# A change to a kernel

A Trainium2 kernel in raw Bass. Each change is traced through the code before it is run; then its result is given, and at the end why.

## The inputs

From the reference program:

~~~python
D_MODEL = 2048
BATCH = 1
SEQ = 512
DEPTH = 1
DEC_BATCH = 8
DEC_SEQ = 1
PAST_LEN = 512
PAGE_SIZE = 128
ATTN_WIDTH = D_MODEL // 2
POOL_WIDTH = D_MODEL - ATTN_WIDTH
N_HEADS = 8
HEAD_DIM = ATTN_WIDTH // N_HEADS // 2
N_QK_HEADS = 2 * N_HEADS
V_DIM = 2 * HEAD_DIM
POOL_WINDOWS = (2, 4, 8, 16)
N_POOL_GROUPS = len(POOL_WINDOWS)
POOL_GROUP = POOL_WIDTH // N_POOL_GROUPS
POOL_STATE = max(POOL_WINDOWS) - 1
PROJ_WIDTH = 3 * ATTN_WIDTH + POOL_WIDTH
D_FF = -(-(8 * D_MODEL) // (3 * 256)) * 256
PLE_DIM = 256
ROPE_THETA = 10000.0
Q_BLOCK = 128
EPS = 1e-6
kernel_name = "hybrid_diffattn_multiscale_pool_decoder_step"
_drawn_inputs = setup_inputs
def setup_inputs(seed: int = 0) -> dict:
    key = jax.random.key(seed)
    ks = jax.random.split(key, 32)
    f = jnp.float32
    n_pages = PAST_LEN // PAGE_SIZE
    n_used = DEC_BATCH * n_pages
    n_pool = n_used + n_used // 4
    nrm = lambda i, shape, s: jax.random.normal(ks[i], shape, f) * s
    page_table = jax.random.permutation(ks[7], n_pool)[:n_used].reshape(DEC_BATCH, n_pages).astype(jnp.int32)
    return {
        "x_prompt": nrm(0, (BATCH, SEQ, D_MODEL), 1.0),
        "x_sample": nrm(1, (DEC_BATCH, DEC_SEQ, D_MODEL), 1.0),
        "p_prompt": nrm(2, (DEPTH, BATCH, SEQ, PLE_DIM), 1.0),
        "p_sample": nrm(3, (DEPTH, DEC_BATCH, DEC_SEQ, PLE_DIM), 1.0),
        "cache_k": nrm(4, (DEPTH, n_pool, PAGE_SIZE, N_QK_HEADS, HEAD_DIM), 1.0),
        "cache_v": nrm(5, (DEPTH, n_pool, PAGE_SIZE, N_HEADS, V_DIM), 1.0),
        "state_pool": nrm(6, (DEPTH, DEC_BATCH, POOL_STATE, POOL_WIDTH), 1.0),
        "page_table": page_table,
        "g_mix": 1.0 + nrm(8, (DEPTH, D_MODEL), 0.02),
        "w_in": nrm(9, (DEPTH, D_MODEL, PROJ_WIDTH), D_MODEL ** -0.5),
        "w_out": nrm(10, (DEPTH, D_MODEL, D_MODEL), D_MODEL ** -0.5),
        "lambda_q1": nrm(11, (DEPTH, HEAD_DIM), 0.1),
        "lambda_k1": nrm(12, (DEPTH, HEAD_DIM), 0.1),
        "lambda_q2": nrm(13, (DEPTH, HEAD_DIM), 0.1),
        "lambda_k2": nrm(14, (DEPTH, HEAD_DIM), 0.1),
        "g_sub": 1.0 + nrm(15, (DEPTH, V_DIM), 0.02),
        "w_pool": nrm(16, (DEPTH, N_POOL_GROUPS, POOL_GROUP, POOL_GROUP), POOL_GROUP ** -0.5),
        "pool_scale": 1.0 + nrm(17, (DEPTH, POOL_WIDTH), 0.02),
        "g_ffn": 1.0 + nrm(18, (DEPTH, D_MODEL), 0.02),
        "w_gate_up": nrm(19, (DEPTH, D_MODEL, 2 * D_FF), D_MODEL ** -0.5),
        "w_down": nrm(20, (DEPTH, D_FF, D_MODEL), D_FF ** -0.5),
        "g_ple": 1.0 + nrm(21, (DEPTH, D_MODEL), 0.02),
        "w_ple_gate": nrm(22, (DEPTH, D_MODEL, D_MODEL), D_MODEL ** -0.5),
        "w_ple_proj": nrm(23, (DEPTH, PLE_DIM, D_MODEL), PLE_DIM ** -0.5),
        "g_final": 1.0 + nrm(24, (D_MODEL,), 0.02),
    }
def setup_inputs(seed=0):
    import zlib
    import numpy as np
    out = dict(_drawn_inputs(seed))
    spreads = {}
    factors = {'g_mix': 2.839,
     'lambda_k2': 3.322,
     'g_sub': 6.166,
     'pool_scale': 5.886,
     'g_ffn': 4.995,
     'g_ple': 8.0,
     'g_final': 2.827}
    for name, (base, spread) in spreads.items():
        noise = np.random.default_rng([zlib.crc32(name.encode()), seed]).standard_normal(out[name].shape)
        drawn = base * np.exp(spread * noise) if base else spread * noise
        out[name] = __import__('jax').numpy.asarray(drawn.astype(out[name].dtype))
    for name, factor in factors.items():
        out[name] = (out[name] * factor).astype(out[name].dtype)
    return out
~~~

## The kernel

This version passes the check below. Parts that the changes do not touch are left out, as marked.

~~~python
from contextlib import ExitStack
import numpy as np
import concourse.bass as bass
from concourse import mybir
ALU = mybir.AluOpType
ACT = mybir.ActivationFunctionType
AX = mybir.AxisListType
F32 = mybir.dt.float32
F32R = mybir.dt.float32r
I32 = mybir.dt.int32
ds = bass.ds
P = 128
D = 2048
SEQ = 512
NB = 8
T = SEQ + NB
HT = T // 2
KD = D // P
NH = 8
HD = 64
AW = NH * P
PW = D - AW
PT = PW // P
WINDOWS = (2, 4, 8, 16)
PS = max(WINDOWS) - 1
DFF = 5632
PLE = 256
PAST = 512
PAGE = 128
NPG = PAST // PAGE
EPS = 1e-6
LAM0 = 0.8 - 0.6
SCALE = HD ** -0.5
BIG = 1e30
SL = 16 * P
FF = DFF // P
# ... lines 37 to 44 stand in the diff
OUT_N = 4 * NH
FFN_N = OUT_N + KD
PLE_N = FFN_N
SLABS = PLE_N + KD
MIXED = PT - 2
OUT_T = 4 * NH + MIXED
FFN_T = OUT_T + KD
PLE_T = FFN_T
RAW_PAIRS = NS // 2
RAW_SLABS = RAW_PAIRS + ND
A11, S1, S2, A12, S3, S4, A22 = range(7)
PLACE = (0, 1, 2, 3, 0, 1, 2)
CELL = (0, 1, 4, 2, 5, 3, 6)
FORMED = {7: 0, 8: 1, 9: 2, 10: 3, 11: 4, 12: 5, 13: 6}
def tile_of(column):
    return column // 2 + HK * (column % 2)
C_ID, C_MASK, C_ONE, C_INV = 0, 128, 256, 384
C_WIN = C_INV + PT * 16
C_SEL = C_WIN + PT * 4
C_PAIR = C_SEL + len(WINDOWS) * NB
C_SGN = C_PAIR + NH
C_EPS = C_SGN + 2
C_SELX = C_EPS + 1
C_ALL = C_SELX + 2 * NH
V_MIX, V_FFN, V_PLE, V_FINAL, V_POOL, V_SUB = 0, 16, 32, 48, 64, 72
V_ALL = 73
LEAD = 6
def k_slab(h):
    return NH + 3 * h
def v_slab(h):
    return NH + 3 * h + 1
def u_slab(h):
    return NH + 3 * h + 2
def turn(i):
    return i + 2 * sum(i >= u_slab(g) for g in (2, 4, 6))
def pool_turn(t):
    return turn(u_slab(2 * (t // 2 + 1))) - 2 + t % 2
MAILS = [(name, g) for g in range(NH) for name in
         (("v", "k", "t0", "s", "w", "pv0", "t1", "pv1", "t2", "x", "t3", "o") if g < NH - 1 else
          ("v", "k", "t0", "s", "new", "w", "pv0", "t1", "pv1", "t2", "x", "t3", "coef", "norm", "o"))]
MAIL = {key: i for i, key in enumerate(MAILS)}
def constants():
    c = np.zeros((P, C_ALL), np.float32)
    c[:, C_ID:C_ID + P] = np.eye(P, dtype=np.float32)
    c[:, C_MASK:C_MASK + P] = np.where(np.arange(P)[None, :] <= np.arange(P)[:, None], 0.0, BIG)
    c[:, C_ONE:C_ONE + P] = 1.0
    for t in range(PT):
        win = WINDOWS[t * len(WINDOWS) // PT]
        c[:, C_INV + 16 * t:C_INV + 16 * (t + 1)] = 1.0 / np.minimum(np.arange(16) + 1, win)
        c[:, C_WIN + 4 * t:C_WIN + 4 * t + 4] = [win >= 4, win >= 8, win >= 16, 1.0 / win]
    for g, win in enumerate(WINDOWS):
        for b in range(NB):
            c[b * PS + PS - (win - 1):(b + 1) * PS, C_SEL + g * NB + b] = 1.0
    for r in range(2 * NH):
        c[r, C_PAIR + r // 2] = 1.0
        c[r, C_SGN + r % 2] = 1.0
    c[:, C_EPS] = EPS
    for n in range(NPG):
        c[32 * n:32 * n + 2 * NH, C_SELX:C_SELX + 2 * NH] = np.eye(2 * NH, dtype=np.float32)
    return c
def rope_tables():
    half = HD // 2
    inv = np.float32(10000.0) ** (-np.arange(half, dtype=np.float32) / np.float32(half))
    pos = np.concatenate([np.arange(SEQ), np.full(NB, PAST)]).astype(np.float32)
    ang = (inv[:, None] * pos[None, :]).astype(np.float32)
    cos, sin = np.cos(ang), np.sin(ang)
# ... lines 111 to 117 stand in the diff
        self.slot = number % 2
        self.home = 2 if isinstance(number, int) and number == 2 else self.slot
        self.turn = number // 2 + half + (RAW_SLABS if number >= PLE_N else 0)
class Steps:
    def __init__(self, eng, sem):
        self.eng, self.sem, self.base, self.k, self.last = eng, sem, 0, 0, None
    def step(self, ins):
        self.k += 1
        ins.then_inc(self.sem, 1)
        self.last = (self.sem, self.base + self.k)
    def says(self, ins, sem, value):
        ins.then_inc(sem, 1)
        self.last = (sem, value)
    def wait(self):
        self.eng.wait_ge(*self.last)
    def loop(self, start, end, per):
        outer = self.base + self.k
        with self.eng.Fori(start, end) as i:
            self.base, self.k = outer + (i - start) * per, 0
            yield i
            assert self.k == per, (self.k, per)
        self.base, self.k = outer + (end - start) * per, 0
def quarter(i):
    s, a = i % 2, i // 2
    return s, a, (slice(0, 2 * P), slice(2 * P, T))[a], (2 * P, T - 2 * P)[a]
def is_first(i):
    return isinstance(i, int) and i == 0
def halves(ap):
    return ap.rearrange("p (a b) -> p a b", a=2)
def layer(nc, x_prompt, x_sample, p_prompt, p_sample, cache_k, cache_v, state_pool, page_table,
          g_mix, w_in, w_out, lq1, lk1, lq2, lk2, g_sub, w_pool, pool_scale, g_ffn, w_gate_up,
          w_down, g_ple, w_ple_gate, w_ple_proj, g_final, const, rope,
          y_prompt, y_sample, k_prompt, v_prompt, pool_prompt, k_sample, v_sample, pool_sample):
    q_rows = nc.dram_tensor("q_rows", (NB, AW), F32, kind="Internal").ap()
    act_hd = nc.dram_tensor("act_high_rows", (FF // 2, P, 7, HT), F32, kind="Internal").ap()
    act_ld = nc.dram_tensor("act_low_rows", (FF // 2, P, 7, HT), F32, kind="Internal").ap()
    h_spill = nc.dram_tensor("h_spill", (P, KD * T), F32, kind="Internal").ap()
    w_in_v = w_in[0].rearrange("(k p) n -> p k n", p=P)
    w_out_v = w_out[0].rearrange("(k p) n -> p k n", p=P)
    w_gu_v = w_gate_up[0].rearrange("(k p) n -> p k n", p=P)
    w_dn_v = w_down[0].rearrange("(k p) n -> p k n", p=P)
    w_pg_v = w_ple_gate[0].rearrange("(k p) n -> p k n", p=P)
    w_pp_v = w_ple_proj[0].rearrange("(k p) n -> p k n", p=P)
    w_pool_v = w_pool[0].rearrange("g (k p) n -> g p k n", p=P)
    k_pages = cache_k[0].rearrange("n t h d -> n t (h d)")
    v_pages = cache_v[0].rearrange("n t h d -> n t (h d)")
    with ExitStack() as ctx:
        def sb(name, shape, dt=F32, where=ctx):
            return where.enter_context(nc.sbuf_tensor(name, shape, dt))
        def ps(name, shape):
            return ctx.enter_context(nc.psum_tensor(name, shape, F32))
        def sem(name):
            return ctx.enter_context(nc.semaphore(name))
        raw = [sb(f"raw{i}", [P, SL]) for i in range(2)]
        wh = [sb(f"w_high{i}", [P, SL], F32R) for i in range(2)]
        wl = [sb(f"w_low{i}", [P, SL], F32R) for i in range(2)]
        with ExitStack() as plain:
            x_plain = [sb(f"x_plain{i}", [P, KD, T], where=plain) for i in range(2)]
        xh = sb("x_high", [P, KD, T], F32R)
        xl = sb("x_low", [P, KD, T], F32R)
        rstd = sb("rstd", [P, T])
        sums = sb("sums", [P, 3 * (T + 16) + T])
        C = sb("constants", [P, C_ALL])
        gains = sb("gains", [P, V_ALL])
        neglam = sb("neglam", [P, 1])
        with ExitStack() as rounded:
            late_r = sb("late_rounded", [P, KD * T], F32R, where=rounded)
        late = sb("late", [P, KD * T])[:, :]
        with ExitStack() as first:
            wh.append(sb("w_high2", [P, SL], F32R, where=first))
            wl.append(sb("w_low2", [P, SL], F32R, where=first))
        keys = sb("key_pages", [P, NPG, AW])
        with ExitStack() as mixing:
            region = sb("region", [P, KD * T], where=mixing)
            with ExitStack() as early:
                k_now = sb("k_now", [P, T], where=early)
                q_now = sb("q_now", [P, T], where=early)
                v_now = sb("v_now", [P, T], where=early)
                v_nat = sb("v_nat", [P, SEQ], where=early)
                nat = sb("nat", [P, T], where=early)
# ... lines 198 to 330 left out
        S = {n: sem(n) for n in names}
# ... lines 332 to 348 left out
        def _(sp):
# ... lines 350 to 399 left out
            load_pages(0, keys, k_pages, k_landed, (S["acc_ready"], 3))
            load_k(0)
            load_v(0)
            load_mix(0)
            sp.wait_ge(S["h_spilled"], 16)
            sp.wait_ge(S["x_low"], KD)
            load_pages(0, pages_v, v_pages, v_landed)
            sp.wait_ge(S["q_stored"], 16)
            load_query(0)
            load_u(0)
            load_k(1)
            sp.wait_ge(S["multiplied"], NPG)
            load_query(1)
            load_pages(1, keys, k_pages, k_landed, (S["dotted"], NPG))
            load_v(1)
            def segment(g):
                load_u(g + 1)
                load_pages(g + 1, pages_v, v_pages, v_landed, (S["mail_ready"], MAIL["x", g] + 1))
                if g < NH - 2:
                    load_k(g + 2)
                    sp.wait_ge(S["multiplied"], NPG * (g + 2))
                    load_query(g + 2)
                    load_pages(g + 2, keys, k_pages, k_landed, (S["dotted"], NPG * (g + 2)))
                    load_v(g + 2)
                if g in (2, 4):
                    sp.wait_ge(S["acc_ready"], pool_turn(g - 1) + 1)
                    load_mix(g // 2)
            for g in range(NH - 1):
                segment(g)
            sp.wait_ge(S["dotted"], NPG * NB)
            load_mix(3)
            load(Slab(OUT_N), w_out_v[:, :, 0:P])
            def src_out(m):
                return w_out_v[:, :, ds(m * P, P)]
            load(Slab(OUT_N + 1), src_out(HK))
            load(Slab(OUT_N, 1), src_out(1))
            load(Slab(OUT_N + 1, 1), src_out(HK + 1))
            sp.wait_ge(S["o_squared"], NH)
            def quarters(x, a):
                return x.rearrange("p (g n) -> p g n", g=2)[:, :, a * 4 * T:(a + 1) * 4 * T]
            for a in range(2):
                sp.dma_start(quarters(late, a), quarters(h_spill, a)).then_inc(h_loaded[a], 16)
            sp.wait_ge(S["onew_low"], 1)
            sp.wait_ge(S["pooled_low"], PT)
            with sp.Fori(2, KD // 2) as j:
                load(Slab(OUT_N, j), src_out(j))
                load(Slab(OUT_N + 1, j), src_out(j + HK))
            def src_ffn(p, up):
                return w_gu_v[:, :, ds(up * DFF + p * P, P)]
            def store_act(t, low):
                sp.wait_ge(S["cell_low"], low)
                for rows, cell in ((act_hd, act_hc), (act_ld, act_lc)):
                    sp.dma_start(rows[ds(t, 1), :, :, :].rearrange("a p c t -> p (a c t)"), cell.bitcast(F32)).then_inc(act_stored, 16)
            def load_pair(n, odd):
                if odd:
                    places, landed = raw_odd, odd_landed
                else:
                    places, landed = [raw[0][:, :], raw[1][:, :]], raw_landed
                for i in (0, 1):
                    sp.dma_start(places[i].rearrange("p (k n) -> p k n", k=KD), src_ffn(n, i)).then_inc(landed[i], 16)
            for i in (0, 1):
                sp.wait_ge(S["w_low_done"], FFN_N - 1 + i)
                sp.dma_start(raw[i][:, :].rearrange("p (k n) -> p k n", k=KD), src_ffn(0, i)).then_inc(raw_landed[i], 16)
            sp.wait_ge(S["t_low"], 3 * (HK - 1))
            sp.wait_ge(S["t4_low"], 2)
            load_pair(1, True)
            sp.wait_ge(S["acc_free"], FFN_T)
            sp.dma_start(h_spill[:, KEPT:], late[:, KEPT:]).then_inc(S["h_saved"], 16)
            def pair_step(n, odd):
                sp.wait_ge(S["part_low"], 7 * (n + 1))
                load_pair(n + 2, odd)
            def load_down(n):
                v, odd = n - NS, n % 2
                t0, places = resident(v // 4)
                q = len(places)
                sp.wait_ge(S["part_low"], 7 * (n - 1))
                for i in (0, 1):
                    place, landed = (raw_odd[i], odd_landed[i]) if odd else (raw[i][:, :], raw_landed[i])
                    m = 2 * (v % 8) + i
                    source = w_dn_v[:, 2 * t0:2 * (t0 + q), m * P:(m + 1) * P].rearrange("p (k two) n -> p two k n", two=2)
# ... lines 480 to 486 stand in the diff
                        .then_inc(op_landed[i], 16)
            def load_wp(j):
                sp.dma_start(wp_raw.rearrange("p (k n) -> p k n", k=2), w_pp_v[:, :, ds(j * 2 * P, 2 * P)])\
                    .then_inc(S["wp_landed"], 16)
            pair_step(0, 0)
            pair_step(1, 1)
            with sp.Fori(0, NS // 2 - 2) as j:
                pair_step(2 * j + 2, 0)
                store_act(j, 2 * j + 2)
                pair_step(2 * j + 3, 1)
            def load_h(i):
                tiles = slice((5 * T, 8 * T, 10 * T)[i], (8 * T, 10 * T, KD * T)[i])
                sp.dma_start(late[:, tiles], h_spill[:, tiles]).then_inc(h_back[i], 16)
            load_down(NS)
            store_act(FF // 2 - 2, FF - 2)
            sp.wait_ge(act_stored, 32 * GROUPS[0])
            for n in range(NS + 1, ALL):
                g, early = divmod(n - NS - 1, 4)
                if early == 0 and g < len(GROUPS) and g != 1:
                    for i in range(4):
                        load_operand(g, i)
                load_down(n)
                if early == 0 and g < len(GROUPS) and g != 1:
                    for i in range(4, 7):
                        load_operand(g, i)
                if n == NS + 4:
                    for i in range(2, 5):
                        load_operand(1, i)
                    load_h(1)
                    load_operand(1, 5)
                elif n == NS + 5:
                    load_operand(1, 6)
                    load_h(2)
                if n == NS + 2:
                    store_act(FF // 2 - 1, FF)
                    sp.wait_ge(act_stored, 32 * (FF // 2))
                elif n == NS + 3:
                    load_h(0)
                    for i in range(2):
                        load_operand(1, i)
            sp.wait_ge(S["part_low"], 7 * (ALL - 1))
            for s in (0, 1):
                load(Slab(PLE_N + s), w_pg_v[:, :, s * P:(s + 1) * P])
            sp.wait_ge(S["part_low"], 7 * ALL)
            sp.dma_start(p_nat, p_prompt[0, 0].rearrange("(b p) n -> p b n", p=P)).then_inc(S["p_landed"], 16)
            sp.dma_start(ps_nat, p_sample[0].rearrange("b s n -> (b s) n")).then_inc(S["p_landed"], 16)
            load_wp(0)
            with sp.Fori(0, KD // 2 - 2) as j:
                sp.wait_ge(S["wp_low"], j + 1)
                load_wp(j + 1)
                for s in (0, 1):
                    load(Slab(PLE_N + s + 2, j), w_pg_v[:, :, ds((2 * j + s + 2) * P, P)])
            sp.wait_ge(S["wp_low"], KD // 2 - 1)
            load_wp(KD // 2 - 1)
            for m in (KD - 2, KD - 1):
                load(Slab(PLE_N + m), w_pg_v[:, :, m * P:(m + 1) * P])
            for n, (b, k) in enumerate(((1, 0), (1, HK), (3, 0), (3, HK))):
                sp.wait_ge(S["y_scaled"], n + 1)
                sp.dma_start(y_rows(b, k), y_cells(b, k)).then_inc(S["y_stored"], 16)
            sp.wait_ge(S["y_scaled"], 5)
            sp.dma_start(y_sample.rearrange("b s n -> (b s) n"), ys_nat).then_inc(S["y_stored"], 16)
            sp.wait_ge(S["misc_stored"], 16)
            sp.wait_ge(S["naturals_stored"], 16 * 4)
            sp.wait_ge(S["nat_stored"], 16 * NH)
            sp.wait_ge(S["v_stored"], 16 * NH)
            sp.wait_ge(S["y_stored"], 16 * 9)
        @block.tensor
        def _(pe):
            def mm(o, l, r, start=True, stop=True):
                return pe.matmul(o, l, r, start=start, stop=stop)
            def product(pair, w_high, w_low, x_high, x_low, first, last):
                for n, (w, x) in enumerate(((w_high, x_high), (w_high, x_low), (w_low, x_high))):
                    for a in (0, 1):
                        ins = mm(pair[:, a, 0:HT], w, x[:, a * HT:(a + 1) * HT],
                                 start=first and n == 0, stop=last and n == 2)
                return ins
            def begin(slab, t, first=False):
                pe.wait_ge(S["w_low_done"], slab.index + 1)
                if not first:
                    pe.wait_ge(S["acc_free"], t - 1)
# ... lines 567 to 736 left out
            def mix(t):
# ... lines 738 to 749 left out
                for a in (0, 1):
                    for k in (0, 1):
                        at = k * 2 * P + m * P
                        ins = mm(pair[:, a, 0:HT], w_mix[g // 3][:, at:at + P],
# ... lines 754 to 919 left out
            def half_product(s, i, bank, start=False, at_tiles=range(HK), needs=None):
                pe.wait_ge(S["part_low"], 7 * s + i + 1)
                at = PLACE[i] % 2 * HS
                w_high, w_low = wh[PLACE[i] // 2], wl[PLACE[i] // 2]
# ... lines 924 to 926 left out
                for k, tile in enumerate(at_tiles):
                    col = slice(at + k * P, at + (k + 1) * P)
# ... lines 929 to 979 left out
            def visit(b, par, s):
# ... lines 981 to 984 left out
                ready = (lambda i: pe.wait_ge(op_landed[i], 32 * (b + 1))) if b < len(GROUPS) else None
# ... lines 986 to 1020 left out
            def project(j, s):
# ... lines 1022 to 1026 left out
                for k in (0, 1):
                    at = k * 2 * P + s * P
                    ins = product(sc, act_h[:, 2, at:at + P], act_l[:, 2, at:at + P],
# ... lines 1030 to 1062 left out
            def half_projection(i):
# ... lines 1064 to 1066 left out
                for k in (0, 1):
                    at = k * 2 * P + s * P
                    w_high, w_low = act_h[:, 2, at:at + P], act_l[:, 2, at:at + P]
# ... lines 1070 to 1108 left out
        def _(act):
# ... lines 1110 to 1134 left out
            for v, at, n in ((g_mix[0], V_MIX, 16), (g_ffn[0], V_FFN, 16), (g_ple[0], V_PLE, 16),
                             (g_final, V_FINAL, 16), (pool_scale[0], V_POOL, 8), (g_sub[0], V_SUB, 1)):
                act.dma_start(vec_nat[at:at + n, :], v.rearrange("(k p) -> k p", p=P))\
# ... lines 1138 to 1231 left out
            def segment(g, fill):
# ... lines 1233 to 1236 left out
                take("t0", g, w_turn[0][:, 0:P], mbank[:, 0:P])
# ... lines 1238 to 1377 left out
            def part(n, i, src, q):
                at = PLACE[i] % 2 * HS
                act.activation(wh[PLACE[i] // 2][:, at:at + q * P], src[:, 0:q * P], ACT.Copy).then_inc(S["part_high"], 1)
# ... lines 1381 to 1574 left out
        def _(dve):
# ... lines 1576 to 1763 left out
            def take_mixed(t):
                dve.wait_ge(S["acc_ready"], pool_turn(t | 1) + 1)
                at = pool_turn(t)
                ts(halves(k_all[:, t, :]), acc[at % 2][:, :, 0:HT], gains[:, V_POOL + t:V_POOL + t + 1], None,
# ... lines 1768 to 1959 left out
            def part(n, i, src, q):
                at, c = PLACE[i] % 2 * HS, q * P
                dve.wait_ge(S["part_high"], 7 * n + i + 1)
                tt(wl[PLACE[i] // 2][:, at:at + c], src[:, 0:c], wh[PLACE[i] // 2][:, at:at + c].bitcast(F32),
# ... lines 1964 to 2242 left out
~~~

## The check

Each version is built for the chip and then run in the instruction-level simulator with its race detector on. The run must end, and the outputs must be finite and agree with the reference within bounds. A version can fail by a data race, a semaphore race, a deadlock, NaN or inf, wrong values, a read of memory that it has not written, or a refusal by the build. The simulator fills memory that was never written with NaN and refuses most reads of bytes that still belong to an earlier tile. The race detector takes semaphore waits and drains, with what follows from them, as order. Queue order serves between TensorE's matmuls and transposes, except in the row-tile case below; on another engine it does not order a compute instruction's write after an earlier compute instruction's read, whatever the distance. It also counts as data races, when nothing orders them, two engines on one PSUM bank and 32-partition quadrant, reads included; two matmuls from different row tiles of one tiling mode into one bank and quadrant; and two Pool instructions in which different Q7 cores both read or both write the same 16 partitions, the cores being counted from each operand's start partition. A wait on an engine's compute instruction covers its earlier compute instructions. Most reads of SBUF or PSUM bytes last written under another tensor's name are refused, padding included.

## Change 1, to the kernel above

~~~diff
--- before.py
+++ after.py
@@ -37,8 +37,9 @@
 NS = FF
 HK = KD // 2
 HS = HK * P
-GROUPS = (4, 4, 4, 4, 3, 3)
-FIRST = (0, 4, 8, 12, 16, 19)
+GROUPS = (5, 3, 4, 4, 3, 3)
+FIRST = (0, 5, 8, 12, 16, 19)
+PLACE = (0, 5, 0, 4, 0, 4)
 BLOCKS = len(GROUPS) + 1
 ND = 4 * BLOCKS
 ALL = NS + ND
@@ -111,7 +112,7 @@
     return np.stack([np.concatenate([cos] * 4), np.concatenate([-sin, sin] * 2)], 1).astype(np.float32)
 def resident(b):
     groups = [g for g in (b - 1, b) if 0 <= g < len(GROUPS)]
-    return FIRST[groups[0]], [4 * (g % 2) + i for g in groups for i in range(GROUPS[g])]
+    return FIRST[groups[0]], [PLACE[g] + i for g in groups for i in range(GROUPS[g])]
 class Slab:
     def __init__(self, number, half=0):
         self.index = number + 2 * half
@@ -480,7 +481,7 @@
                     for a in (0, 1):
                         sp.dma_start(place[:, a * HS:a * HS + q * P].rearrange("p (k n) -> p k n", k=q), source[:, a]).then_inc(landed, 16)
             def load_operand(g, i):
-                n, t0, at = GROUPS[g], FIRST[g], 4 * (g % 2)
+                n, t0, at = GROUPS[g], FIRST[g], PLACE[g]
                 sp.wait_ge(S["prod_done"], 7 * (NS - 1 + (4 * g if g > 1 else 0)) + i + 1)
                 for place, rows in zip(views[i], (act_hd, act_ld)):
                     sp.dma_start(place[:, at:at + n, :].bitcast(F32), rows[t0:t0 + n, :, CELL[i], :].rearrange("m p t -> p m t"))\
~~~

### Trace

1. Hunks in order.
 - `GROUPS` becomes (5, 3, 4, 4, 3, 3) and `FIRST` becomes (0, 5, 8, 12, 16, 19). A module name `PLACE = (0, 5, 0, 4, 0, 4)` is added just before `BLOCKS`.
 - `resident(b)` takes slots from `PLACE[g] + i` instead of `4 * (g % 2) + i`.
 - `load_operand` takes `at` from `PLACE[g]`. It writes `views[i]` slots `at:at + n` by DMA, counted on `op_landed[i]`.

2. Counts. 5+3+4+4+3+3 = 22 = FF // 2, and the prefix sums are 0, 5, 8, 12, 16, 19, so `FIRST` agrees. `BLOCKS` stays 7, `ND` 28, `ALL` 72. The resident sizes per block are 5, 8, 7, 8, 7, 6, 3. All are at most 8, so `q * P` fits inside `HS`.

3. Store order. `sp.wait_ge(act_stored, 32 * GROUPS[0])` now waits for 160, which is five stores of two DMAs at 16 each. Group 0 reads DRAM rows 0 to 4. Before that wait, the loop issues 20 stores and `store_act(FF // 2 - 2, FF - 2)` one more, so 160 is reachable. The sum can be filled by later stores' partial completions, which the Trainium skill warns of for DMAs sharing a semaphore. The old value 128 had the same form, and whether `cell_low` settles it depends on left-out lines. This is left aside.

4. The new name. Is `PLACE` free? It is not: some lines further down the module has `PLACE = (0, 1, 2, 3, 0, 1, 2)`, next to `CELL`, outside the diff. That assignment runs later at import and replaces the new tuple. `resident` and `load_operand` look the global up when called, so both see (0, 1, 2, 3, 0, 1, 2). The Strassen users, `PLACE[i] % 2 * HS` and `wh[PLACE[i] // 2]`, keep the values they had, and index 6 still exists.

5. Slots by hand with the surviving tuple.
 - Group 0: `at` = 0, n = 5, slots 0 to 4.
 - Group 1: `at` = 1, n = 3, slots 1 to 3.
 - Group 2: `at` = 2, slots 2 to 5.
 - Group 3: `at` = 3, slots 3 to 6.
 - Group 4: `at` = 0, slots 0 to 2.
 - Group 5: `at` = 1, slots 1 to 3.
 `resident(1)` returns [0, 1, 2, 3, 4, 1, 2, 3]. Groups 0 and 1 should be present together and share slots 1 to 3. Every access stays below slot 8, so no bound is exceeded.

6. Does some wait hold group 1's load until group 0 is no longer read? Block 0 covers steps NS to NS + 3 (`v // 4`) and block 1 covers NS + 4 to NS + 7. Both have group 0 resident. `load_operand(0, i)` is issued at n = NS + 1. `load_operand(1, 0)` and `(1, 1)` come at n = NS + 3, and the others at NS + 4 and NS + 5. Their wait is `prod_done` at least 7 * (NS - 1) + i + 1, because g = 1 contributes 0. That covers only the last products of the gate/up phase, none of block 0.

7. Do the neighbouring waits on SP close it? Before `load_operand(1, 0)`, `load_down(NS + 3)` waits `part_low` at least 7 * (NS + 2), which is 322. That proves weight parts through step NS + 1. The parts of steps NS + 2 and NS + 3 can still be pending, and so can their products over group 0's slots 1 to 3 of `views[0]`. The `act_stored` wait concerns stores and `load_h(0)` adds no wait on a block 0 product. So the DMA writes slots 1 to 3 while the tensor engine's block 0 reads of them remain unordered. In the earlier version group 1 wrote slots 4 to 7, so this early wait was harmless.

8. Later groups. Group 2 waits for `prod_done` 7 * (NS + 7) + i + 1, the end of block 1, when group 0 is dead. Yet it writes slots 2 to 5 and group 1, live in block 2, sits in 1 to 3. This is again a live overwrite: block 2 still reads slots 2 and 3. Groups 3 and 4 have the same kind of overlap only between 2 and 3 (slots 3 to 5).

9. Even where timing were harmless, block 1 would use group 1's tiles for weights of group 0 in slots 1 to 3, giving wrong values. The body of `visit` is left out, but its slots for the resident groups come from the same table or from the loads' placement, and neither avoids the overwrite.

10. Ranking. The unordered DMA write over live operand slots at n = NS + 3 is structural and comes before the wrong sums reach any output. The build has nothing to refuse, since shapes match, and no wait count becomes unreachable. The forecast is a data race in `views[i]`, slots 1 to 3, between `load_operand(1, i)` and the tensor engine's block 0 reads, with wrong values behind it.

Verdict before the run: it fails with a data race (chance of passing: 3 in 100).

### Result

The version failed with a data race.

~~~text
RaceCondition: Single-core race (core 0)
READ(x_high) without proper synchronization with prior op WRITE(x_high) that updates operand_landed0 to 48, but this READ only waited on operand_landed0 >= 32. The prior op is SDMA packets on HWDGE queue of SP (qSPDynamicHW) engines 0,1,2,3,4,5,6,7,8,9,10,11,12,13,14,15 (#301 on engine 0).
Prior Instruction I-1223 :  SP DMACopy wait:S[prod_done]>=302 out=[dt.float32@x_high_set+520:[[8320, 128], [520, 3], [1, 260]]] in=[dt.float32@act_high_rows_set+1164800:[[1820, 128], [232960, 3], [1, 260]]] queue=qSPDynamicHW mode=Copy oob_is_err=True cce_op=AluOpType.bypass single_packet=False ant_dge_precooked=True  update:S[operand_landed0]+=16
Current Instruction I-7787 :  PE Matmult out=[dt.float32@acc0_set:[[1024, 128], [1, 260]]] in=[dt.float32r@x_high_set+520:[[8320, 128], [1, 260]], dt.float32r@w_high0_set+128:[[2048, 128], [1, 128]]] start_tensor_calc=False stop_tensor_calc=False tile_size=(128, 128) tile_position=(0, 0) 
  Fi
~~~

## Trying a fix

Steps 4 to 7 found this. Instruction I-1223 is `load_operand(1, 0)`: `prod_done` >= 302, `x_high` offset 520, slot 1, raising `operand_landed0` to 48. I-7787 is the matmul reading that slot after waiting for 32. Only a distinct name for the new table restores group 1's offset 5.

~~~diff
--- before.py
+++ after.py
@@ -40,5 +40,5 @@
 GROUPS = (5, 3, 4, 4, 3, 3)
 FIRST = (0, 5, 8, 12, 16, 19)
-PLACE = (0, 5, 0, 4, 0, 4)
+GROUP_AT = (0, 5, 0, 4, 0, 4)
 BLOCKS = len(GROUPS) + 1
 ND = 4 * BLOCKS
@@ -113,5 +113,5 @@
 def resident(b):
     groups = [g for g in (b - 1, b) if 0 <= g < len(GROUPS)]
-    return FIRST[groups[0]], [PLACE[g] + i for g in groups for i in range(GROUPS[g])]
+    return FIRST[groups[0]], [GROUP_AT[g] + i for g in groups for i in range(GROUPS[g])]
 class Slab:
     def __init__(self, number, half=0):
@@ -482,5 +482,5 @@
                         sp.dma_start(place[:, a * HS:a * HS + q * P].rearrange("p (k n) -> p k n", k=q), source[:, a]).then_inc(landed, 16)
             def load_operand(g, i):
-                n, t0, at = GROUPS[g], FIRST[g], PLACE[g]
+                n, t0, at = GROUPS[g], FIRST[g], GROUP_AT[g]
                 sp.wait_ge(S["prod_done"], 7 * (NS - 1 + (4 * g if g > 1 else 0)) + i + 1)
                 for place, rows in zip(views[i], (act_hd, act_ld)):
~~~

Groups now occupy slots 0-4, 5-7, 0-3, 4-7, 0-2 and 4-6, so neighbouring groups are disjoint, and each group from 2 on loads only after the group it replaces is dead. The `PLACE` of the seven products is untouched. The risks are left-out code that assumes four tiles in group 0 or 1, and the wait of 160 on `act_stored`; the variable sizes already used for groups 4 and 5 make the first unlikely. Chance of passing: 82 in 100.

The patched version passed the check.

The pass confirms that the overlap is gone and that the left-out code accepts groups of five and three tiles. The patch cures the fault, adds no wait and keeps the new grouping whole. "Only a distinct name" is too strong: computing the start as `8 - GROUPS[g] if g % 2 else 0` in both places would also put group 1 in slots 5 to 7. The patched version was not run on a chip.

## Why change 1 failed

The deciding rule is that a compute instruction's read and a DMA write of the same bytes need an order from semaphore waits or drains, with what follows from them. The Trainium skill's architecture overview calls unsynchronised access a real hazard. Before the change, `4 * (g % 2)` kept group 1 in slots 4 to 7, so its early wait needed no order against block 0's reads. A chip could be harmed too: nothing keeps group 1's data from landing on live group 0 operands (chip not run).

The trace in hindsight. The forecast of a data race was right. Step 4 decided it by finding the second `PLACE`; steps 5 to 7 gave the slots and the early wait.

Step 8 is false in "only between 2 and 3 (slots 3 to 5)": with the surviving tuple groups 4 and 5 also overlap, 0 to 2 against 1 to 3, in slots 1 and 2.

Step 9 rested on the left-out body of `visit`, and its wrong values were not reached.

The later overlaps of step 8 are absent from the patched version. The `act_stored` doubt of step 3 stands there unchanged; the check, which also looks for semaphore races, raised none on it, and the lines that would show the order of the stores are left out.

To carry over. When a change adds a module-level table, search the rest of the module for another assignment of that name, then recompute the slots with the value that survives and compare groups resident together.
